# A change to a kernel

A Trainium2 kernel in Tile for eight cores. Each change is traced through the code before it is run; then its result is given, and at the end why.

## The inputs

From the reference program:

~~~python
D_MODEL = 1024
BATCH = 1
SEQ = 256
DEPTH = 1
GRID_W = 64
CTX_LEN = 256
W_CONV = 1024
CONV_K = 31
W_LRU = 1024
LRU_HEADS = 8
LRU_HEAD_DIM = W_LRU // LRU_HEADS
LRU_CONV_K = 4
LRU_C = 8.0
N_GROUPS = 4
EXPERTS_PER_GROUP = 4
N_EXPERTS = N_GROUPS * EXPERTS_PER_GROUP
TOP_K_IN_GROUP = 2
D_EXPERT = 512
EPS = 1e-6
SPLITS = (W_CONV, 2 * W_CONV, 2 * W_CONV + W_LRU, 2 * W_CONV + 2 * W_LRU, 2 * W_CONV + 2 * W_LRU + D_MODEL)
REC0 = 2 * W_CONV + W_LRU
REC1 = 2 * W_CONV + 2 * W_LRU
IN_COLS = 2 * W_CONV + 2 * W_LRU + 2 * D_MODEL
kernel_name = "hybrid_conformer_rglru_hmoe_prefix_block"
~~~

The reference program's inputs, by name, type and shape, before any split over the cores:

~~~text
x: bfloat16 [1, 256, 1024]
c: bfloat16 [1, 1024]
ctx: bfloat16 [1, 256, 1024]
c_ctx: bfloat16 [1024]
w_ada: bfloat16 [1, 1024, 6144]
b_ada: bfloat16 [1, 6144]
g_mix: bfloat16 [1, 1024]
w_in: bfloat16 [1, 1024, 6144]
b_in: bfloat16 [1, 6144]
conv_w: bfloat16 [1, 31, 1024]
conv_b: bfloat16 [1, 1024]
ln_g: bfloat16 [1, 1024]
ln_b: bfloat16 [1, 1024]
w_pa: bfloat16 [1, 1024, 1024]
lru_conv_w: bfloat16 [1, 4, 1024]
lru_conv_b: bfloat16 [1, 1024]
w_r_f: bfloat16 [1, 8, 128, 128]
b_r_f: bfloat16 [1, 8, 128]
w_i_f: bfloat16 [1, 8, 128, 128]
b_i_f: bfloat16 [1, 8, 128]
lam_f: bfloat16 [1, 1024]
w_r_b: bfloat16 [1, 8, 128, 128]
b_r_b: bfloat16 [1, 8, 128]
w_i_b: bfloat16 [1, 8, 128, 128]
b_i_b: bfloat16 [1, 8, 128]
lam_b: bfloat16 [1, 1024]
w_pb: bfloat16 [1, 1024, 1024]
w_o: bfloat16 [1, 1024, 1024]
g_ffn: bfloat16 [1, 1024]
w_grp: bfloat16 [1, 1024, 4]
b_grp: bfloat16 [1, 4]
w_er: bfloat16 [1, 1024, 16]
b_er: bfloat16 [1, 16]
w_gate: bfloat16 [1, 16, 1024, 512]
w_up: bfloat16 [1, 16, 1024, 512]
w_down: bfloat16 [1, 16, 512, 1024]
g_final: bfloat16 [1024]
~~~

## The kernel

This version passes the check below.

~~~python
from concourse import mybir
import concourse.bass as bass
DT = mybir.dt
F32, F16, BF16 = DT.float32, DT.float16, DT.bfloat16
ACT = mybir.ActivationFunctionType
OP = mybir.AluOpType
AX = mybir.AxisListType
ALL = ("core_a", "core_b", "hbm")
G8 = [list(range(8))]
C = 96
EPS = 1e-6
TAPS = 31
def input_shard_spec():
    own = {
        "conv_w": (None, None, ALL),
        "conv_b": (None, ALL),
        "ln_g": (None, ALL),
        "ln_b": (None, ALL),
        "w_pa": (None, None, ALL),
        "lru_conv_w": (None, None, ALL),
        "lru_conv_b": (None, ALL),
        "lam_f": (None, ALL),
        "lam_b": (None, ALL),
        "w_pb": (None, None, ALL),
        "w_o": (None, None, ALL),
        "w_grp": (None, ALL, None),
        "w_er": (None, ALL, None),
        "w_gate": (None, ALL, None, None),
        "w_up": (None, ALL, None, None),
        "w_down": (None, ALL, None, None),
    }
    for s in ("r", "i"):
        for d in ("f", "b"):
            own[f"w_{s}_{d}"] = (None, ALL, None, None)
            own[f"b_{s}_{d}"] = (None, ALL, None)
    return own
def kernel(tc, ins, outs):
    with tc.sbuf_pool(name="sb", bufs=1) as sb, tc.psum_pool(name="ps", bufs=8) as pp:
        with tc.manual_schedule():
            build(tc, ins, outs[0], sb, pp)
def build(tc, ins, out, sb, pp):
    nc = tc.nc
    V, S, T, PL = nc.vector, nc.scalar, nc.tensor, nc.gpsimd
    def t(shape, dt, name, tag=None):
        return sb.tile(shape, dt, name=name, tag=tag or name)
    def bank(name, shape=(128, 512), dt=F32):
        return pp.tile(list(shape), dt, name=name, tag="bank")
    def load(dst, src, after=None, q=nc.sync):
        d = q.dma_start(out=dst, in_=src)
        if after is not None:
            tc.add_manual_dep(d.ins, after.ins.name, mybir.DependencyInfo(mybir.DependencyClass.Sync, mybir.DependencyReason.DATA), reason="keeps the queues free for the exchange")
        return d
    cc_sb = t([128, 2, 8], BF16, "cc_sb")
    pr1 = t([56, 128], BF16, "pr1")
    prA = t([42, 128], BF16, "prA")
    lamc = t([128, 2], BF16, "lamc")
    prC = t([4, 128], BF16, "prC")
    xin = t([128, 4, 1024], BF16, "xin")
    dact = t([128, 4], F32, "dact")
    eps_t = t([128, 1], F32, "eps_t")
    wm = t([128, 512], F16, "wm")
    V.memset(eps_t[:], EPS)
    V.memset(wm[:], 0.0)
    for i, n in enumerate(("lam_f", "lam_b")):
        load(lamc[:, i:i + 1], ins[n][0].rearrange("(p o) -> p o", o=1), q=PL)
    load(cc_sb[:, 0, :], ins["c"][0].rearrange("(p k) -> p k", k=8))
    load(cc_sb[:, 1, :], ins["c_ctx"][:].rearrange("(p k) -> p k", k=8), q=S)
    S.activation(dact[:, 0:1], eps_t[:], ACT.Tanh)
    def load_x(b, q=nc.sync, after=None):
        load(xin[:, b, :], (ins["ctx"] if b < 2 else ins["x"])[0, (b % 2) * 128:(b % 2) * 128 + 128, :], after, q)
    load_x(0, S)
    pid = nc.partition_id()
    wada = ins["w_ada"][0].rearrange("(p k) c -> p k c", k=8)
    wa1 = t([128, 8, 256], BF16, "wa1")
    load(pr1[0:48, :], ins["b_ada"][0].rearrange("(r c) -> r c", c=128), q=S)
    load(prA[35:36, :], ins["lru_conv_b"][:], q=S)
    load(prA[36:42, :], ins["b_in"][0].rearrange("(j c) -> j c", j=6)[:, bass.ds(pid * 128, 128)], q=S)
    load_x(2)
    load_x(3)
    load(wa1[:], wada[:, :, bass.ds(pid * 256, 256)])
    win = ins["w_in"][0].rearrange("(k p) c -> p k c", p=128)
    w_in = [t([128, 8, 128], BF16, f"win{j}") for j in range(6)]
    wa2 = t([128, 8, 512], BF16, "wa2")
    pr3 = t([19, 128], BF16, "pr3")
    xo = t([128, 2, 128], BF16, "xo")
    wr16 = t([128, 20], BF16, "wr16")
    br = t([1, 20], BF16, "br")
    wg_lru = t([128, 4, 128], BF16, "wg_lru")
    wp = {n: t([128, 8, 128], BF16, n) for n in ("w_pb", "w_pa", "w_o")}
    wgt = [t([128, 8, 512], BF16, f"w_gate{e}") for e in range(2)]
    wup = [t([128, 8, 512], BF16, f"w_up{e}") for e in range(2)]
    wdn = [t([128, 4, 1024], BF16, f"wdn{e}") for e in range(2)]
    def load_win(j, after=None):
        load(w_in[j][:], win[:, :, bass.ds(pid * 128 + j * 1024, 128)], after)
    def load_expert(n, e, after=None, ks=(0, 8)):
        w = {"w_gate": wgt, "w_up": wup, "w_down": wdn}[n][e]
        nk = w.shape[1]
        k0, k1 = ks[0], min(ks[1], nk)
        load(w[:, k0:k1, :], ins[n][0, e].rearrange("(k p) f -> p k f", p=128)[:, k0:k1, :], after)
    a1r = t([128, 8, 4], F32, "a1r")
    a2r = t([128, 8, 4], F32, "a2r")
    lbr = t([128, 8, 20], F32, "lbr")
    st2r = t([128, 8, 4], F32, "st2r")
    y_h = [t([128, 8, 128], F16, f"y_all{b}") for b in range(2)]
    s_h = [t([128, 8, 128], F16, f"s_all{b}") for b in range(2)]
    m_h = [t([128, 8, 128], F16, f"m_all{b}") for b in range(2)]
    st5r = t([128, 8, 42], F32, "st5r")
    xs_all = t([128, 8, 256], F16, "xs_all")
    xres = t([128, 8, 32], F16, "xres")
    r6 = [t([128, 8, 128], F16, f"r6{h}") for h in range(2)]
    r6b = t([128, 8, 256], F16, "r6b")
    jr = t([128, 8, 4], F32, "jr")
    o_q = [t([128, 8, 256], BF16, f"o{q}") for q in range(4)]
    dsts = [a1r, a2r, lbr, st2r, *y_h, *s_h, *m_h, st5r, xs_all, xres, *r6, r6b, jr, *o_q]
    with tc.collective(replica_groups=G8, shared_outs=[d[:] for d in dsts], sems=len(dsts)) as cc:
        sem = {id(d): s for d, s in zip(dsts, cc.sems)}
        def gather(dst, src, a2a=False, rows=(0, 128), by_channel=False):
            kw = dict(rearrange="R p S f -> S p R f") if a2a else dict(repeat="R p f -> S p R f")
            if by_channel:
                kw = dict(repeat="R (a k) f -> S (R a) k f", sizes={"k": 8})
            d = dst[rows[0]:rows[1]]
            inc = cc.remote_dma_broadcast_einops(d, src, remote_sem=sem[id(dst)], **kw)
            cc.wait_inc(sem[id(dst)], inc, acquire=[d])
        ones32 = t([128, 128], F32, "ones32")
        V.memset(ones32[:], 1.0)
        id32 = t([128, 128], F32, "id32")
        PL.memset(id32[:], 0.0)
        PL.affine_select(out=id32[:], in_=id32[:], compare_op=OP.not_equal, fill=1.0, base=0, pattern=[[-1, 128]], channel_multiplier=1)
        load(pr1[48:56, :], ins["g_mix"][0].rearrange("(r c) -> r c", c=128), q=PL)
        load(prA[0:31, :], ins["conv_w"][0], q=PL)
        load(prA[31:35, :], ins["lru_conv_w"][0], q=PL)
        for i, n in enumerate(("b_r_f", "b_i_f", "b_r_b", "b_i_b")):
            load(prC[i:i + 1, :], ins[n][0], q=PL)
        cf = t([128, 2, 8], F32, "cf")
        V.tensor_scalar(cf[:], cc_sb[:], scalar1=0.5, scalar2=None, op0=OP.mult)
        id16 = t([128, 128], F16, "id16")
        V.tensor_copy(id16[:], id32[:])
        idb = t([128, 128], BF16, "idb")
        V.tensor_copy(idb[:], id32[:])
        ones16 = t([128, 128], F16, "ones16")
        V.memset(ones16[:], 1.0)
        inv16 = t([128, 1], F16, "inv16")
        V.memset(inv16[:], 1.0 / 1024)
        mhalf = t([128, 4], F32, "mhalf")
        V.memset(mhalf[:], -0.5)
        quarter = t([128, 1], F32, "quarter")
        V.memset(quarter[:], 0.25)
        xrp = t([128, 2, 259], F16, "xrp")
        V.memset(xrp[:, :, 0:2], 0.0)
        V.memset(xrp[:, :, 258:259], 0.0)
        zp = t([128, 4, 94], F16, "zp")
        V.memset(zp[:, :, 0:15], 0.0)
        V.memset(zp[:, :, 79:94], 0.0)
        wbank = bank("wbank")
        def warm(n):
            for _ in range(n):
                T.matmul(wbank[:], wm[:, 0:128], wm[:], start=True, stop=True)
        cth = t([128, 2, 8], F32, "cth")
        S.activation(cth[:], cf[:], ACT.Tanh)
        sc16 = t([128, 8, 2], F16, "sc16")
        V.scalar_tensor_tensor(sc16[:].rearrange("p k v -> p v k"), cth[:], 1.0, cf[:], op0=OP.add, op1=OP.mult)
        ss = t([128, 6], F32, "ss")
        rs = t([128, 4], F32, "rs")
        vs = t([128, 4], F32, "vs")
        dr = t([128, 4, 128], F16, "dr")
        junk = t([128, 2, 1024], F16, "junk")
        def sq_act(b, lo, hi, col):
            S.activation(junk[:, 0, lo:hi], xin[:, b, lo:hi], ACT.Square, accum_out=ss[:, col:col + 1])
        def sq_dve(b, lo, hi, col):
            return V.scalar_tensor_tensor(junk[:, 1, lo:hi], xin[:, b, lo:hi], 1.0, xin[:, b, lo:hi], op0=OP.mult, op1=OP.mult, accum_out=ss[:, col:col + 1])
        lab = t([128, 2], F32, "lab")
        S.activation(lab[:], lamc[:], ACT.Abs)
        lex = t([128, 2], F32, "lex")
        ex = S.activation(lex[:], lab[:], ACT.Exp, scale=-1.0)
        lln = t([128, 2], F32, "lln")
        S.activation(lln[:], lex[:], ACT.Ln, bias=ones32[:, 0:1])
        sq_act(3, 0, 512, 2)
        S.activation(dact[:, 2:3], lln[:, 0:1], ACT.Tanh)
        warm(13)
        load_x(1, after=ex)
        load_win(3, sq_dve(0, 0, 1024, 0))
        lmx = t([128, 2], F32, "lmx")
        V.tensor_scalar(lmx[:], lamc[:], scalar1=-1.0, scalar2=0.0, op0=OP.mult, op1=OP.max)
        sq_dve(2, 0, 1024, 1)
        sp = t([128, 2], F32, "sp")
        V.tensor_add(sp[:], lmx[:], lln[:])
        sq_dve(3, 512, 1024, 4)
        pa1 = bank("pa1")
        for b in range(2):
            for k in range(8):
                e1 = T.matmul(pa1[:, 2 * b:2 * b + 2], wa1[:, k, b * 128:b * 128 + 128], sc16[:, k, :], start=(k == 0), stop=(k == 7))
        a1s = t([128, 4], F32, "a1s")
        V.tensor_copy(a1s[:], pa1[:, 0:4])
        gather(a1r, a1s[:])
        for j in (1, 0):
            load_win(j, e1)
        for i, n in enumerate(("w_r_f", "w_i_f", "w_r_b", "w_i_b")):
            load(wg_lru[:, i, :], ins[n][0, 0])
        load_win(2)
        load(pr3[0:8, :], ins["g_ffn"][0].rearrange("(r c) -> r c", c=128))
        load(pr3[8:16, :], ins["g_final"][:].rearrange("(r c) -> r c", c=128))
        load(pr3[16:17, :], ins["conv_b"][:])
        load(pr3[17:18, :], ins["ln_g"][:])
        load(pr3[18:19, :], ins["ln_b"][:])
        load_win(4)
        load_win(5)
        for n in ("w_pb", "w_pa", "w_o"):
            load(wp[n][:], ins[n][0].rearrange("(p k) c -> p k c", k=8))
        load(xo[:], ins["x"][0].rearrange("(b p) d -> p b d", p=128)[:, :, bass.ds(pid * 128, 128)])
        wr_v, br_v = (w[:].rearrange("p (g c) -> p g c", c=5) for w in (wr16, br))
        load(wr_v[:, :, 0:1], ins["w_grp"][0].rearrange("p (g c) -> p g c", c=1))
        load(wr_v[:, :, 1:5], ins["w_er"][0].rearrange("p (g c) -> p g c", c=4))
        load(br_v[:, :, 0:1], ins["b_grp"][:].rearrange("p (g c) -> p g c", c=1))
        load(br_v[:, :, 1:5], ins["b_er"][:].rearrange("p (g c) -> p g c", c=4))
        load(wa2[:], wada[:, :, bass.ds(pid * 512 + 2048, 512)])
        load_expert("w_gate", 0, ks=(0, 5))
        ptp = bank("ptp", (128, 1024), BF16)
        T.transpose(ptp[:, 128:184], pr1[:], idb[0:56, 0:56])
        ptpA = bank("ptpA", (128, 1024), BF16)
        T.transpose(ptpA[:, 0:42], prA[:], idb[0:42, 0:42])
        warm(7)
        sq_act(1, 0, 512, 3)
        def rstd(c):
            V.tensor_scalar(vs[:, c], ss[:, c], scalar1=1.0 / 1024, scalar2=EPS, op0=OP.mult, op1=OP.add)
            PL.tensor_tensor(out=rs[:, c], in0=vs[:, c], in1=mhalf[:, c], op=OP.pow)
        def diag(b, c, eng=V):
            eng.tensor_scalar(dr[:, b, :], id16[:], scalar1=rs[:, c:c + 1], scalar2=None, op0=OP.mult)
        m4 = t([128, 2], F32, "m4")
        V.tensor_scalar(m4[:], sp[:], scalar1=-4.0, scalar2=None, op0=OP.mult)
        V.tensor_add(ss[:, 2:3], ss[:, 2:3], ss[:, 4:5])
        rstd(slice(1, 3))
        pt1 = t([128, 56], F32, "pt1")
        V.tensor_copy(pt1[:], ptp[:, 128:184])
        sq_dve(1, 512, 1024, 5)
        diag(2, 1)
        diag(3, 2)
        a1 = t([128, 16, 2], F32, "a1")
        V.tensor_add(a1[:], a1r[:].rearrange("p r (b v) -> p (r b) v", v=2), pt1[:, 0:16].unsqueeze(2).broadcast_to([128, 16, 2]))
        V.tensor_add(ss[:, 3:4], ss[:, 3:4], ss[:, 5:6])
        g1 = t([128, 8, 2], F32, "g1")
        V.scalar_tensor_tensor(g1[:], a1[:, 8:16, :], 1.0, pt1[:, 48:56].unsqueeze(2).broadcast_to([128, 8, 2]), op0=OP.add, op1=OP.mult)
        rstd(slice(0, 4, 3))
        ptA = t([128, 42], F32, "ptA")
        V.tensor_copy(ptA[:], ptpA[:, 0:42])
        sh16 = t([128, 8, 2], F16, "sh16")
        V.tensor_copy(sh16[:], a1[:, 0:8, :])
        ptAh = t([128, 2], F32, "ptAh")
        PL.tensor_scalar(ptAh[:], ptA[:, 40:42], scalar1=0.5, scalar2=None, op0=OP.mult)
        pb = bank("pb", (128, 6, 2))
        bj = t([128, 6, 2], F32, "bj")
        def shift(j):
            for k in range(8):
                T.matmul(pb[:, j, :], w_in[j][:, k, :], sh16[:, k, :], start=(k == 0), stop=(k == 7))
            V.tensor_scalar(bj[:, j, :], pb[:, j, :], scalar1=ptA[:, 36 + j:37 + j], scalar2=1.0 if j in (2, 3) else 0.5, op0=OP.add, op1=OP.mult)
        hx = t([128, 8, 512], F16, "hx")
        for q in (1, 0):
            v = 1 - q
            lo = 256 * q
            for kk in range(4):
                tp = bank(f"tp{q}{kk}", (128, 2, 256))
                for k2 in range(2):
                    k = kk * 2 + k2
                    for b in range(2):
                        T.matmul(tp[:, k2, b * 128:b * 128 + 128], xin[:, 2 * q + b, k * 128:k * 128 + 128], dr[:, 2 * q + b, :], start=True, stop=True)
                if kk % 2 == 0:
                    for k in (kk * 2, kk * 2 + 1):
                        S.activation(hx[:, k, lo:lo + 256], tp[:, k % 2, :], ACT.Identity, scale=g1[:, k, v:v + 1])
                else:
                    V.tensor_tensor(hx[:, 2 * kk:2 * kk + 2, lo:lo + 256], tp[:], g1[:, 2 * kk:2 * kk + 2, v:v + 1].broadcast_to([128, 2, 256]), op=OP.mult)
                if (q, kk) == (1, 1):
                    diag(0, 0)
                    diag(1, 3)
            if q == 1:
                shift(3)
        def pcol(i):
            return ptA[:, i:i + 1]
        dg = t([128, 35, 128], BF16, "dg")
        for lo_, hi_ in ((31, 35), (0, 8), (8, 16), (16, 24), (24, TAPS)):
            PL.tensor_tensor(out=dg[:, lo_:hi_, :], in0=idb[:].unsqueeze(1).broadcast_to([128, hi_ - lo_, 128]), in1=ptA[:, lo_:hi_].unsqueeze(2).broadcast_to([128, hi_ - lo_, 128]), op=OP.mult)
        def proj(j, lo, n, ps):
            for k in range(8):
                T.matmul(ps, w_in[j][:, k, :], hx[:, k, lo:lo + n], start=(k == 0), stop=(k == 7))
        pxr = [bank("pxr0"), bank("pxr1")]
        xc = t([128, 512], F16, "xc")
        pv = bank("pv")
        thv = t([128, 256], F32, "thv")
        pu = bank("pu")
        py = bank("py")
        proj(3, 256, 256, pxr[1][:, 0:256])
        S.activation(xrp[:, 1, 2:258], pxr[1][:, 0:256], ACT.Identity, bias=bj[:, 3, 0:1])
        proj(3, 0, 256, pxr[0][:, 0:256])
        V.tensor_scalar(xrp[:, 0, 2:258], pxr[0][:, 0:256], scalar1=bj[:, 3, 1:2], scalar2=None, op0=OP.add)
        def conv4(h):
            p = bank(f"pxc{h}")
            for i in range(4):
                T.matmul(p[:, 0:256], dg[:, 31 + i, :], xrp[:, h, i:i + 256], start=(i == 0), stop=(i == 3))
            return p
        pc1 = conv4(1)
        S.activation(xc[:, 256:512], pc1[:, 0:256], ACT.Identity, bias=pcol(35))
        shift(1)
        pc0 = conv4(0)
        V.tensor_scalar(xc[:, 0:256], pc0[:, 0:256], scalar1=pcol(35), scalar2=None, op0=OP.add)
        proj(1, 256, 256, pv[:, 0:256])
        S.activation(thv[:], pv[:, 0:256], ACT.Tanh, bias=bj[:, 1, 0:1], scale=0.5)
        pts = bank("pts", (128, 1024), BF16)
        T.transpose(pts[:, 128:132], prC[:], idb[0:4, 0:4])
        ptCh = t([128, 4], F32, "ptCh")
        V.tensor_scalar(ptCh[:], pts[:, 128:132], scalar1=0.5, scalar2=None, op0=OP.mult)
        th, a_, bx, e2, sq = {}, {}, {}, {}, {}
        def gate(i):
            pg = bank(f"pg{i}")
            T.matmul(pg[:], wg_lru[:, i, :], xc[:], start=True, stop=True)
            th[i] = t([128, 512], F32, f"th{i}")
            S.activation(th[i][:], pg[:], ACT.Tanh, bias=ptCh[:, i:i + 1], scale=0.5)
        def a_of(d):
            a_[d] = t([128, 512], F32, f"a{d}")
            S.activation(a_[d][:], th[2 * d][:], ACT.Exp, bias=m4[:, d:d + 1], scale=m4[:, d:d + 1])
        def e2_of(d):
            e2[d] = t([128, 512], F32, f"e2{d}")
            PL.tensor_mul(e2[d][:], a_[d][:], a_[d][:])
        def bx_of(d, eng):
            bx[d] = t([128, 512], F16, f"bx{d}")
            eng.scalar_tensor_tensor(bx[d][:], th[2 * d + 1][:], 1.0, xc[:], op0=OP.add, op1=OP.mult)
        gate(0)
        gate(2)
        proj(0, 256, 256, pu[:, 0:256])
        shift(0)
        uh = t([128, 256], F32, "uh")
        V.tensor_scalar(uh[:], pu[:, 0:256], scalar1=0.5, scalar2=bj[:, 0, 0:1], op0=OP.mult, op1=OP.add)
        V.scalar_tensor_tensor(zp[:, :, 15:79], thv[:].rearrange("p (r n) -> p r n", r=4), 1.0, uh[:].rearrange("p (r n) -> p r n", r=4), op0=OP.add, op1=OP.mult)
        proj(2, 256, 256, py[:, 0:256])
        shift(2)
        a_of(0)
        e2_of(0)
        a_of(1)
        e2_of(1)
        gate(1)
        gate(3)
        yg = t([128, 256], F32, "yg")
        y2 = t([128, 256], F32, "y2")
        y3 = t([128, 256], F32, "y3")
        V.tensor_scalar(yg[:], py[:, 0:256], scalar1=bj[:, 2, 0:1], scalar2=None, op0=OP.add)
        V.tensor_mul(y2[:], yg[:], yg[:])
        V.scalar_tensor_tensor(y3[:], y2[:], 1.0 / 0.044715, yg[:], op0=OP.add, op1=OP.mult)
        thy = t([128, 256], F32, "thy")
        S.activation(thy[:], y3[:], ACT.Tanh, scale=0.7978845608028654 * 0.044715)
        pp3 = bank("pp3", (128, 1024), BF16)
        T.transpose(pp3[:, 0:19], pr3[:], idb[0:19, 0:19])
        pt3 = t([128, 19], F32, "pt3")
        V.tensor_copy(pt3[:], pp3[:, 0:19])
        pt3h = t([128, 3], F32, "pt3h")
        V.tensor_scalar(pt3h[:], pt3[:, 16:19], scalar1=0.5, scalar2=None, op0=OP.mult)
        bx_of(0, V)
        bx_of(1, V)
        gy = t([128, 256], F32, "gy")
        PL.tensor_scalar(gy[:], thy[:], scalar1=1.0, scalar2=None, op0=OP.add)
        PL.tensor_mul(gy[:], gy[:], yg[:])
        pz = bank("pz")
        for i in range(TAPS):
            T.matmul(pz[:, 0:256].rearrange("p (r n) -> p r n", r=4), dg[:, i, :], zp[:, :, i:i + 64], start=(i == 0), stop=(i == TAPS - 1))
        for d in range(2):
            sq[d] = t([128, 512], F16, f"sq{d}")
            S.activation(sq[d][:], e2[d][:], ACT.Sqrt, bias=quarter[:], scale=-0.25)
        zc = t([128, 256], F16, "zc")
        zq = t([128, 256], BF16, "zq")
        S.activation(zc[:], pz[:, 0:256], ACT.Identity, bias=pt3[:, 16:17])
        V.tensor_mul(bx[0][:], bx[0][:], sq[0][:])
        PL.tensor_mul(bx[1][:], bx[1][:], sq[1][:])
        e2q = S.activation(zq[:], zc[:], ACT.Square)
        pst = bank("pst")
        for b in range(2):
            T.matmul(pst[:, b:b + 1], zc[:, b * 128:b * 128 + 128], inv16[:], start=True, stop=True)
        for b in range(2):
            T.matmul(pst[:, 2 + b:3 + b], zq[:, b * 128:b * 128 + 128], inv16[:], start=True, stop=True)
        h0, h1 = th[0], th[2]
        st2 = t([128, 4], F32, "st2")
        S.activation(st2[:], pst[:, 0:4], ACT.Identity)
        S.activation(dact[:, 3:4], st2[:, 0:1], ACT.Tanh)
        gather(st2r, st2[:])
        load_expert("w_gate", 0, e2q, ks=(5, 8))
        load_expert("w_up", 0, e2q, ks=(0, 3))
        pzT = bank("pzT", (128, 1024), F16)
        for b in range(2):
            T.transpose(pzT[:, b * 128:b * 128 + 128], zc[:, b * 128:b * 128 + 128], id16[:])
        zS = t([128, 256], F16, "zS")
        S.activation(zS[:], pzT[:, 0:256], ACT.Identity)
        pgab = bank("pgab")
        proj(4, 256, 256, pgab[:, 0:256])
        proj(5, 256, 256, pgab[:, 256:512])
        pbm = bank("pbm", (128, 2, 2))
        for j in (4, 5):
            for k in range(8):
                T.matmul(pbm[:, j - 4, :], w_in[j][:, k, :], sh16[:, k, :], start=(k == 0), stop=(k == 7))
        V.tensor_tensor_scan(h0[:], a_[0][:], bx[0][:], 0.0, op0=OP.mult, op1=OP.add)
        hs = t([128, 256], F32, "hs", tag="thy")
        yb = t([128, 2, 128], F16, "yb")
        mom = t([128, 4], F32, "mom")
        msq = t([128, 2], F32, "msq")
        var = t([128, 2], F32, "var")
        def scan1(b, prev):
            c = slice(256 + b * 128, 384 + b * 128)
            V.tensor_tensor_scan(h1[:, c][:, ::-1], a_[1][:, c][:, ::-1], bx[1][:, c][:, ::-1], prev, op0=OP.mult, op1=OP.add)
        def hs_of(b):
            c = slice(256 + b * 128, 384 + b * 128)
            V.tensor_add(hs[:, b * 128:b * 128 + 128], h0[:, c], h1[:, c])
        def yb_of(b):
            d = V.scalar_tensor_tensor(yb[:, b, :], hs[:, b * 128:b * 128 + 128], 0.5, gy[:, b * 128:b * 128 + 128], op0=OP.mult, op1=OP.mult)
            gather(y_h[b], yb[:, b, :], by_channel=True)
            return d
        V.tensor_tensor_scan(h1[:, 0:256][:, ::-1], a_[1][:, 0:256][:, ::-1], bx[1][:, 0:256][:, ::-1], 0.0, op0=OP.mult, op1=OP.add)
        scan1(1, h1[:, 0:1])
        hs_of(1)
        ey = yb_of(1)
        load_expert("w_up", 0, ey, ks=(3, 4))
        scan1(0, h1[:, 384:385])
        V.tensor_reduce(mom[:], st2r[:].rearrange("p r c -> p c r"), axis=AX.X, op=OP.add)
        hs_of(0)
        V.tensor_mul(msq[:], mom[:, 0:2], mom[:, 0:2])
        V.tensor_sub(var[:], mom[:, 2:4], msq[:])
        lr = t([128, 2], F32, "lr")
        V.tensor_scalar(var[:], var[:], scalar1=0.0, scalar2=EPS, op0=OP.max, op1=OP.add)
        yb_of(0)
        PL.tensor_tensor(out=lr[:], in0=var[:], in1=mhalf[:, 0:2], op=OP.pow)
        zn = t([128, 2, 128], F16, "zn")
        zt = t([128, 256], F32, "zt")
        zh = t([128, 256], F32, "zh", tag="uh")
        s16 = t([128, 2, 128], F16, "s16")
        pzn = {}
        def zn_of(b, eng):
            eng.tensor_scalar(zn[:, b, :], zS[:, b * 128:b * 128 + 128], scalar1=mom[:, b:b + 1], scalar2=lr[:, b:b + 1], op0=OP.subtract, op1=OP.mult)
        zn_of(1, V)
        zn_of(0, V)
        V.scalar_tensor_tensor(bj[:, 4:6, :], pbm[:], 0.5, ptAh[:].unsqueeze(2).broadcast_to([128, 2, 2]), op0=OP.mult, op1=OP.add)
        for b in (1, 0):
            for i in range(2):
                pzn[b, i] = bank(f"pzn{b}{i}", (128, 1024), F16)
                T.transpose(pzn[b, i][:, 0:128], zn[:, b, :], id16[:])
            c = slice(b * 128, b * 128 + 128)
            S.activation(zt[:, c], pzn[b, 0][:, 0:128], ACT.Tanh, bias=pt3h[:, 2:3], scale=pt3h[:, 1:2])
        S.activation(zh[:, 0:128], pzn[0, 1][:, 0:128], ACT.Identity, bias=pt3h[:, 2:3], scale=pt3h[:, 1:2])
        pa2 = bank("pa2")
        for b in range(4):
            for k in range(8):
                T.matmul(pa2[:, 2 * b:2 * b + 2], wa2[:, k, b * 128:b * 128 + 128], sc16[:, k, :], start=(k == 0), stop=(k == 7))
        pxo = bank("pxo", (128, 1024), BF16)
        for b in range(2):
            T.transpose(pxo[:, b * 128:b * 128 + 128], xo[:, b, :], idb[:])
        a2s = t([128, 4], F32, "a2s")
        S.activation(a2s[:], pa2[:, 0:8].rearrange("p (b v) -> p b v", v=2)[:, :, 0], ACT.Identity)
        tha = t([128, 256], F32, "tha")
        thb = t([128, 256], F32, "thb")
        S.activation(thb[:], pgab[:, 256:512], ACT.Tanh, bias=bj[:, 5, 0:1], scale=0.5)
        S.activation(tha[:], pgab[:, 0:256], ACT.Tanh, bias=bj[:, 4, 0:1], scale=0.5)
        S.activation(dact[:, 0:1], zt[:, 0:1], ACT.Sqrt, bias=eps_t[:], scale=0.0)
        def zh_of(b):
            V.tensor_scalar(zh[:, b * 128:b * 128 + 128], pzn[b, 1][:, 0:128], scalar1=pt3h[:, 1:2], scalar2=pt3h[:, 2:3], op0=OP.mult, op1=OP.add)
        def s16_of(b):
            d = V.scalar_tensor_tensor(s16[:, b, :], zt[:, b * 128:b * 128 + 128], 1.0, zh[:, b * 128:b * 128 + 128], op0=OP.add, op1=OP.mult)
            gather(s_h[b], s16[:, b, :], by_channel=True)
            return d
        zh_of(1)
        s16_of(1)
        e3 = s16_of(0)
        gather(a2r, a2s[:])
        load_expert("w_up", 0, e3, ks=(4, 7))
        xt = t([128, 256], F32, "xt", tag="yg")
        V.tensor_copy(xt[:], pxo[:, 0:256])
        wr32 = t([128, 20], F32, "wr32")
        V.tensor_copy(wr32[:], wr16[:])
        br32 = t([1, 20], F32, "br32")
        V.tensor_scalar(br32[:], br[:], scalar1=0.125, scalar2=None, op0=OP.mult)
        a2 = t([128, 32], F32, "a2")
        def a2_of():
            V.tensor_add(a2[:], a2r[:].rearrange("p r b -> p (r b)"), pt1[:, 16:48])
            V.tensor_copy(ow[:, 2:3], a2[:, bass.ds(pid + 8, 1)])
        ow = t([128, 3], F32, "ow")
        shb = t([128, 128], F32, "shb")
        g2 = t([128, 8], F32, "g2")
        pm = [bank(f"pm{b}") for b in range(2)]
        plb = bank("plb")
        mb = t([128, 256], F32, "mb", tag="y3")
        ma = t([128, 256], F32, "ma", tag="y2")
        m16 = t([128, 2, 128], F16, "m16")
        pmb = [bank(f"pmb{b}") for b in range(2)]
        def branch(ps, w, z):
            for k in range(8):
                T.matmul(ps[:, 0:128], wp[w][:, k, :], z[:, k, :], start=(k == 0), stop=(k == 7))
        warm(3)
        branch(pmb[1], "w_pb", y_h[1])
        warm(1)
        branch(pmb[0], "w_pb", y_h[0])
        branch(pm[1], "w_pa", s_h[1])
        branch(pm[0], "w_pa", s_h[0])
        lbs = t([128, 20], F32, "lbs")
        for b in (1, 0):
            c = slice(b * 128, b * 128 + 128)
            V.scalar_tensor_tensor(mb[:, c], thb[:, c], 1.0, pmb[b][:, 0:128], op0=OP.add, op1=OP.mult)
        a2_of()
        for b in (1, 0):
            c = slice(b * 128, b * 128 + 128)
            V.scalar_tensor_tensor(ma[:, c], tha[:, c], 1.0, pm[b][:, 0:128], op0=OP.add, op1=OP.mult)
            e4 = V.tensor_add(m16[:, b, :], ma[:, c], mb[:, c])
            gather(m_h[b], m16[:, b, :], by_channel=True)
            if b == 1:
                V.tensor_scalar(shb[:], ones32[:], scalar1=ow[:, 2:3], scalar2=None, op0=OP.mult)
        T.matmul(plb[:, 0:20], shb[:], wr32[:], start=True, stop=False)
        T.matmul(plb[:, 0:20], ones32[0:1, :], br32[:], start=False, stop=True)
        V.scalar_tensor_tensor(g2[:], a2[:, 16:24], 1.0, pt3[:, 0:8], op0=OP.add, op1=OP.mult)
        V.tensor_scalar(ow[:, 0:1], a2[:, bass.ds(pid, 1)], scalar1=0.5, scalar2=None, op0=OP.mult)
        V.tensor_copy(ow[:, 1:2], g2[:, bass.ds(pid, 1)])
        V.tensor_copy(lbs[:], plb[:, 0:20])
        gather(lbr, lbs[:])
        load_expert("w_up", 0, e4, ks=(7, 8))
        load_expert("w_gate", 1, e4, ks=(0, 5))
        wrg = t([128, 20], F32, "wrg")
        V.tensor_scalar(wrg[:], wr16[:], scalar1=ow[:, 1:2], scalar2=None, op0=OP.mult)
        gfd = t([128, 8, 128], BF16, "gfd", tag="win4")
        for k in range(8):
            V.tensor_scalar(gfd[:, k, :], idb[:], scalar1=pt3[:, 8 + k:9 + k], scalar2=None, op0=OP.mult)
        tri = t([128, 128], F16, "tri")
        PL.affine_select(out=tri[:], in_=ones16[:], compare_op=OP.is_gt, fill=0.0, base=0, pattern=[[1, 128]], channel_multiplier=-1)
        iot = t([128, 3 * C], F16, "iot")
        PL.iota(iot[:], pattern=[[1, 3 * C]], base=1, channel_multiplier=0, allow_small_or_imprecise_dtypes=True)
        warm(3)
        po = [bank(f"po{b}") for b in range(2)]
        prt = bank("prt")
        pxs = bank("pxs", (128, 256), F16)
        x2 = t([128, 256], F32, "x2", tag="gy")
        xs16 = t([128, 256], F16, "xs16")
        xq = t([128, 256], BF16, "xq")
        for b in (1, 0):
            for k in range(8):
                T.matmul(po[b][:, 0:128], wp["w_o"][:, k, :], m_h[b][:, k, :], start=(k == 0), stop=(k == 7))
        cs = [slice(b * 128, b * 128 + 128) for b in range(2)]
        def x2_of(b):
            V.scalar_tensor_tensor(x2[:, cs[b]], po[b][:, 0:128], ow[:, 0:1], xt[:, cs[b]], op0=OP.mult, op1=OP.add)
            S.activation(xq[:, cs[b]], x2[:, cs[b]], ACT.Square)
        def hi(b):
            V.tensor_scalar(xs16[:, cs[b]], x2[:, cs[b]], scalar1=ow[:, 1:2], scalar2=None, op0=OP.mult)
        x2_of(1)
        hi(1)
        x2_of(0)
        hi(0)
        for b in (1, 0):
            c = cs[b]
            T.matmul(prt[:, 21 * b:21 * b + 20], x2[:, c], wrg[:], start=True, stop=True)
            T.matmul(prt[:, 21 * b + 20:21 * b + 21], xq[:, c], ones16[:, 0:1], start=True, stop=True)
            if b == 1:
                T.transpose(pxs[:, c], xs16[:, c], id16[:])
        T.transpose(pxs[:, cs[0]], xs16[:, cs[0]], id16[:])
        xsn = t([128, 256], F16, "xsn")
        x2h = t([128, 256], F16, "x2h")
        PL.tensor_copy(x2h[:], x2[:])
        st5 = t([128, 42], F32, "st5")
        e5 = V.tensor_copy(st5[:], prt[:, 0:42])
        gather(st5r, st5[:])
        S.activation(xsn[:], pxs[:], ACT.Identity)
        gather(xs_all, xsn[:])
        gather(xres, x2h[:].rearrange("p (s n) -> p s n", s=8), a2a=True)
        load_expert("w_gate", 1, e5, ks=(5, 8))
        load_expert("w_up", 1)
        load_expert("w_down", 0)
        for h_ in range(2):
            load(wdn[1][:, :, h_ * 512:h_ * 512 + 512], ins["w_down"][0, 1].rearrange("(k p) f -> p k f", p=128)[:, :, h_ * 512:h_ * 512 + 512])
        lb = t([128, 20], F32, "lb")
        V.tensor_reduce(lb[:], lbr[:].rearrange("p r c -> p c r"), axis=AX.X, op=OP.add)
        lb9 = t([128, 1, 9], F32, "lb9")
        V.tensor_copy(lb9[:, 0, 0:5], lb[:, bass.ds(pid // 2 * 5, 5)])
        V.tensor_copy(lb9[:, 0, 5:9], lb[:, 0:20:5])
        lgr = st5r[:].rearrange("p r (b c) -> p b c r", b=2)
        ssq = t([128, 2], F32, "ssq")
        V.tensor_reduce(ssq[:], lgr[:, :, 20, :], axis=AX.X, op=OP.add)
        rms = t([128, 2], F32, "rms")
        S.activation(rms[:], ssq[:], ACT.Sqrt, bias=eps_t[:], scale=1.0 / 1024)
        S.activation(dact[:, 1:2], rms[:, 0:1], ACT.Exp)
        own9 = t([128, 2, 9], F32, "own9")
        V.tensor_reduce(own9[:, :, 5:9], lgr[:, :, 0:20:5, :], axis=AX.X, op=OP.add)
        V.tensor_reduce(own9[:, :, 0:5], lgr[:, :, bass.ds(pid // 2 * 5, 5), :], axis=AX.X, op=OP.add)
        lo = t([128, 2, 9], F32, "lo")
        V.tensor_tensor(lo[:], lb9[:].broadcast_to([128, 2, 9]), rms[:].unsqueeze(2).broadcast_to([128, 2, 9]), op=OP.mult)
        V.tensor_add(lo[:], lo[:], own9[:])
        lg4 = lo[:, :, 5:9]
        gm = t([128, 2], F32, "gm")
        V.tensor_reduce(gm[:], lg4, axis=AX.X, op=OP.max)
        ahead = t([128, 2, 4, 4], F32, "ahead")
        V.tensor_tensor(ahead[:], lo[:, :, 1:5].unsqueeze(2).broadcast_to([128, 2, 4, 4]), lo[:, :, 1:5].unsqueeze(3).broadcast_to([128, 2, 4, 4]), op=OP.is_gt)
        isg = t([128, 2, 1], F32, "isg")
        V.tensor_tensor(isg[:], lo[:, :, 0:1], gm[:].unsqueeze(2), op=OP.is_ge)
        cnt_ = t([128, 2, 4], F32, "cnt_")
        V.tensor_reduce(cnt_[:], ahead[:], axis=AX.X, op=OP.add)
        mo = t([128, 2, 4], F16, "mo")
        V.scalar_tensor_tensor(mo[:], cnt_[:], 1.5, isg[:].broadcast_to([128, 2, 4]), op0=OP.is_lt, op1=OP.mult)
        r2 = t([128, 2], F32, "r2")
        V.reciprocal(r2[:], rms[:])
        own2 = bass.ds(pid % 2 * 2, 2)
        mown = t([128, 2, 2], F32, "mown")
        V.tensor_copy(mown[:], mo[:, :, own2])
        gd = t([128, 2, 4], F32, "gd")
        V.tensor_sub(gd[:], lg4, gm[:].unsqueeze(2).broadcast_to([128, 2, 4]))
        ge = t([128, 2, 4], F32, "ge")
        V.tensor_mul(ge[:], gd[:], r2[:].unsqueeze(2).broadcast_to([128, 2, 4]))
        S.activation(ge[:], ge[:], ACT.Exp)
        S.activation(dact[:, 0:1], ge[:, 0, 0:1], ACT.Silu)
        warm(13)
        ppos = bank("ppos")
        T.matmul(ppos[:, 0:2], tri[:], mo[:, 0, own2], start=True, stop=True)
        T.matmul(ppos[:, 2:4], tri[:], mo[:, 1, own2], start=True, stop=False)
        T.matmul(ppos[:, 2:4], ones16[:], mo[:, 0, own2], start=False, stop=True)
        warm(5)
        posf = t([128, 2, 2], F32, "posf")
        V.scalar_tensor_tensor(posf[:], ppos[:, 0:4].rearrange("p (b e) -> p b e", b=2), 1.0, mown[:], op0=OP.add, op1=OP.mult)
        def slot_mat(p, name, scale):
            pm_ = t([128, 2, 2, C], F16, f"{name}{p}", tag=name)
            for b in range(2):
                for e in range(2):
                    (PL if p == 0 and (b, e) == (1, 1) else V).tensor_scalar(pm_[:, b, e, :], iot[:, p * C:p * C + C], scalar1=posf[:, b, e:e + 1], scalar2=scale(b, e), op0=OP.is_equal, op1=OP.mult)
            return pm_
        def gather_mat(p):
            return slot_mat(p, "P", lambda b, e: r2[:, b:b + 1])
        P0 = gather_mat(0)
        def most_of():
            lga = t([128, 2, 20], F32, "lga")
            for b in range(2):
                V.tensor_reduce(lga[:, b, :], lgr[:, b, 0:20, :], axis=AX.X, op=OP.add)
            for b in range(2):
                V.scalar_tensor_tensor(lga[:, b, :], lb[:], rms[:, b:b + 1], lga[:, b, :], op0=OP.mult, op1=OP.add)
            pen = t([128, 2, 4], F32, "pen")
            V.tensor_scalar(pen[:], gd[:], scalar1=0.0, scalar2=-3e38, op0=OP.is_lt, op1=OP.mult)
            em = t([128, 2, 16], F32, "em")
            V.tensor_add(em[:].rearrange("p b (g e) -> p b g e", g=4), lga[:].rearrange("p b (g c) -> p b g c", c=5)[:, :, :, 1:5], pen[:].unsqueeze(3).broadcast_to([128, 2, 4, 4]))
            top = t([128, 2, 8], F32, "top")
            for b in range(2):
                V.max(top[:, b, :], em[:, b, :])
            mask = t([128, 2, 16], F16, "mask")
            V.tensor_tensor(mask[:], em[:], top[:, :, 1:2].broadcast_to([128, 2, 16]), op=OP.is_ge)
            return mask
        def weights():
            gs = t([128, 2], F32, "gs")
            V.tensor_reduce(gs[:], ge[:], axis=AX.X, op=OP.add)
            two = t([128, 2, 4], F32, "two")
            V.scalar_tensor_tensor(two[:], cnt_[:], 1.5, lo[:, :, 1:5], op0=OP.is_lt, op1=OP.mult)
            hg = t([128, 2], F32, "hg")
            V.reciprocal(hg[:], gs[:])
            tsum = t([128, 2], F32, "tsum")
            V.tensor_reduce(tsum[:], two[:], axis=AX.X, op=OP.add)
            V.tensor_scalar(hg[:], hg[:], scalar1=0.5, scalar2=None, op0=OP.mult)
            lead = t([128, 2, 4], F32, "lead")
            V.scalar_tensor_tensor(lead[:], lo[:, :, 1:5], 2.0, tsum[:].unsqueeze(2).broadcast_to([128, 2, 4]), op0=OP.mult, op1=OP.subtract)
            V.tensor_mul(lead[:], lead[:], r2[:].unsqueeze(2).broadcast_to([128, 2, 4]))
            tl = t([128, 2, 4], F32, "tl")
            S.activation(tl[:], lead[:], ACT.Tanh, scale=0.5)
            cb = t([128, 2, 2], F32, "cb")
            V.scalar_tensor_tensor(cb[:], tl[:, :, own2], 1.0, hg[:].unsqueeze(2).broadcast_to([128, 2, 2]), op0=OP.add, op1=OP.mult)
            return cb
        st = {}
        def moe_front(p, pm_):
            hm = t([128, 8, 2 * C], F16, f"hm{p}", tag="hx")
            for k in range(8):
                ph = bank(f"ph{p}_{k}")
                for b in range(2):
                    T.matmul(ph[:, 0:2 * C], xs_all[:, k, b * 128:b * 128 + 128], pm_[:, b].rearrange("p e c -> p (e c)"), start=(b == 0), stop=(b == 1))
                if k % 2 == 0:
                    V.tensor_scalar(hm[:, k, :], ph[:, 0:2 * C], scalar1=a2[:, 8 + k:9 + k], scalar2=None, op0=OP.add)
                else:
                    S.activation(hm[:, k, :], ph[:, 0:2 * C], ACT.Identity, bias=a2[:, 8 + k:9 + k])
            return hm
        def scatter_mat(p):
            return slot_mat(p, "Pc", lambda b, e: st["cb"][:, b, e:e + 1])
        def moe_back(p, hm, mats, write, late=None):
            pgu, ac = {}, []
            for e in range(2):
                for w, nm in ((wgt, "g"), (wup, "u")):
                    ps = bank(f"p{nm}{p}{e}", (128, 4, 128))
                    pgu[nm, e] = ps
                    for f in range(4):
                        if "pc" not in pgu and (e, nm, f) == (0, "g", 1):
                            pgu["pc"] = mats()
                        for k in range(8):
                            T.matmul(ps[:, f, 0:C], w[e][:, k, f * 128:f * 128 + 128], hm[:, k, e * C:e * C + C], start=(k == 0), stop=(k == 7))
                sg = t([128, 4, C], F32, f"sg{p}{e}", tag=("win0", "win2")[e])
                S.activation(sg[:], pgu["g", e][:, :, 0:C], ACT.Silu)
                if e == 1 and late is not None:
                    late()
                a = t([128, 4, C], F16, f"ac{p}{e}", tag=f"ac{e}")
                V.tensor_mul(a[:], sg[:], pgu["u", e][:, :, 0:C])
                ac.append(a)
            y16 = []
            for e in range(2):
                yy = t([C, 1024], F16, f"yy{p}{e}", tag=("win3", "win1")[e])
                for h_ in range(2):
                    pd = bank(f"pd{p}{e}{h_}")
                    for f in range(4):
                        T.matmul(pd[0:C, :], ac[e][:, f, :], wdn[e][:, f, h_ * 512:h_ * 512 + 512], start=(f == 0), stop=(f == 3))
                    if h_ == 0:
                        V.tensor_copy(yy[:, 0:512], pd[0:C, :])
                    else:
                        S.activation(yy[:, 512:1024], pd[0:C, :], ACT.Identity)
                y16.append(yy)
                if e == 0:
                    pS = bank(f"pS{p}", (128, 2, 256), F16)
                    for e_ in range(2):
                        for b in range(2):
                            T.transpose(pS[0:C, e_, b * 128:b * 128 + 128], pgu["pc"][:, b, e_, :], id16[:])
                    Sm = t([C, 2, 256], F16, f"Sm{p}", tag="Sm")
                    V.tensor_copy(Sm[:], pS[0:C])
            for k in range(8):
                pq = bank(f"pq{p}_{k}")
                for e in range(2):
                    T.matmul(pq[:, 0:256], y16[e][:, k * 128:k * 128 + 128], Sm[:, e, :], start=(e == 0), stop=(e == 1))
                write(k, pq[:, 0:256])
        hm0 = moe_front(0, P0)
        acc = t([128, 2, 8, 4, 32], F16, "acc", tag="junk")
        def write0(k, ps):
            o = acc[:, k // 4, :, k % 4, :]
            if k % 2 == 0:
                V.tensor_scalar(o, ps.rearrange("p (s n) -> p s n", s=8), scalar1=a2[:, 24 + k:25 + k], scalar2=None, op0=OP.mult)
            else:
                S.activation(o, ps.rearrange("p (s n) -> p s n", s=8), ACT.Identity, scale=a2[:, 24 + k:25 + k])
            if k % 4 == 3:
                gather(r6[k // 4], acc[:, k // 4].rearrange("p s k n -> p s (k n)"), a2a=True)
        cnti = t([1, 1], mybir.dt.int32, "cnti")
        def mats0():
            st["cb"] = weights()
            pc0 = scatter_mat(0)
            mask = most_of()
            st["mask"] = mask
            return pc0
        def late0():
            mask = st["mask"]
            pcn = bank("pcn")
            T.matmul(pcn[0:1, 0:16], ones16[:, 0:1], mask[:, 0, :], start=True, stop=False)
            T.matmul(pcn[0:1, 0:16], ones16[:, 0:1], mask[:, 1, :], start=False, stop=True)
            cnt = t([1, 1], F32, "cnt")
            V.tensor_reduce(cnt[:], pcn[0:1, 0:16], axis=AX.X, op=OP.max)
            V.tensor_copy(cnti[:], cnt[:])
        moe_back(0, hm0, mats0, write0, late0)
        of = t([128, 256], BF16, "of")
        def final(arm):
            xrf = xres[:].rearrange("p k n -> p (k n)")
            pf = [bank(f"pf{arm}{h}") for h in range(2)]
            pss = bank(f"pss{arm}")
            pyo = [bank(f"pyo{arm}{i}") for i in range(2)]
            xf16 = t([128, 8, 32], F16, f"xf16{arm}", tag="xf16")
            xfq = t([128, 8, 32], BF16, f"xfq{arm}", tag="xfq")
            late = [[r6b[:, r, h * 128:h * 128 + 128] for r in range(8)] if arm else [] for h in range(2)]
            for h in range(2):
                T.matmul(pf[h][:, 0:128], id16[:], xrf[:, h * 128:h * 128 + 128], start=True, stop=False)
            for h in range(2):
                parts = late[h] + [r6[h][:, r, :] for r in range(8)]
                for n, z in enumerate(parts):
                    T.matmul(pf[h][:, 0:128], id16[:], z, start=False, stop=(n == len(parts) - 1))
                ks = slice(4 * h, 4 * h + 4)
                S.activation(xfq[:, ks, :].rearrange("p k n -> p (k n)"), pf[h][:, 0:128], ACT.Square)
                V.tensor_copy(xf16[:, ks, :].rearrange("p k n -> p (k n)"), pf[h][:, 0:128])
            for h in range(2):
                for q in range(4):
                    for k in range(4 * h, 4 * h + 4):
                        T.matmul(pss[32 * q:32 * q + 32, 0:1], xfq[:, k, :], ones16[:, 0:1], start=(k == 0), stop=(k == 7))
                for k in range(4 * h, 4 * h + 4):
                    q = k // 2
                    T.matmul(pyo[k % 2][32 * q:32 * q + 32, 0:128], xf16[:, k, :], gfd[:, k, :], start=True, stop=True)
            rfl = t([128, 1], F32, f"rfl{arm}", tag="rfl")
            S.activation(rfl[:], pss[:, 0:1], ACT.Sqrt, bias=eps_t[:], scale=1.0 / 1024)
            rf = t([128, 1], F32, f"rf{arm}", tag="rf")
            V.reciprocal(rf[:], rfl[:])
            V.tensor_scalar(of[:, 0:128], pyo[0][:, 0:128], scalar1=rf[:], scalar2=None, op0=OP.mult)
            S.activation(of[:, 128:256], pyo[1][:, 0:128], ACT.Identity, scale=rf[:])
        S.activation(dact[:, 2:3], eps_t[:], ACT.Sqrt)
        most = nc.values_load(cnti[0:1, 0:1], min_val=0, max_val=256)
        with tc.If(most > C, preferred_fallthrough_block=False) as overflow:
            accx = t([128, 8, 256], F32, "accx", tag="xin")
            accb = t([128, 8, 8, 32], F16, "accb", tag="wa1")
            def write1(k, ps):
                V.tensor_scalar(accx[:, k, :], ps, scalar1=a2[:, 24 + k:25 + k], scalar2=None, op0=OP.mult)
            def write2(k, ps):
                V.scalar_tensor_tensor(accb[:, :, k, :], ps.rearrange("p (s n) -> p s n", s=8), a2[:, 24 + k:25 + k], accx[:, k, :].rearrange("p (s n) -> p s n", s=8), op0=OP.mult, op1=OP.add)
            for p, wr in ((1, write1), (2, write2)):
                moe_back(p, moe_front(p, gather_mat(p)), lambda: scatter_mat(p), wr)
            gather(r6b, accb[:].rearrange("p s k n -> p s (k n)"), a2a=True)
            final(1)
        with overflow.Else():
            final(0)
        gather(jr, a1s[:])
        for q in range(4):
            gather(o_q[q], of[32 * q:32 * q + 32, :], rows=(32 * q, 32 * q + 32))
    od = out[0].rearrange("(r t) (q c) -> q t r c", t=32, q=4)
    for q in range(4):
        eng = nc.sync if q % 2 == 0 else nc.scalar
        eng.dma_start(out=od[q], in_=o_q[q][32 * q:32 * q + 32])
~~~

## The check

Each version is built for the chip and then run in the instruction-level simulator with its race detector on. The run must end, and the outputs must be finite and agree with the reference within bounds. A version can fail by a data race, a semaphore race, a deadlock, NaN or inf, wrong values, a read of memory that it has not written, or a refusal by the build. The simulator fills memory that was never written with NaN and refuses most reads of bytes that still belong to an earlier tile. Tile gives a tile its slot at its first write; tiles of one tag take their slots in the order in which the code first writes them, while other ready work may be reordered; a deadlock over slots is found when the kernel is built.

## Change 1, to the kernel above

~~~diff
--- before.py
+++ after.py
@@ -378,7 +378,6 @@
         S.activation(dact[:, 3:4], st2[:, 0:1], ACT.Tanh)
         gather(st2r, st2[:])
         load_expert("w_gate", 0, e2q, ks=(5, 8))
-        load_expert("w_up", 0, e2q, ks=(0, 3))
         pzT = bank("pzT", (128, 1024), F16)
         for b in range(2):
             T.transpose(pzT[:, b * 128:b * 128 + 128], zc[:, b * 128:b * 128 + 128], id16[:])
@@ -391,6 +390,13 @@
         for j in (4, 5):
             for k in range(8):
                 T.matmul(pbm[:, j - 4, :], w_in[j][:, k, :], sh16[:, k, :], start=(k == 0), stop=(k == 7))
+        pa2 = bank("pa2")
+        for b in range(4):
+            for k in range(8):
+                T.matmul(pa2[:, 2 * b:2 * b + 2], wa2[:, k, b * 128:b * 128 + 128], sc16[:, k, :], start=(k == 0), stop=(k == 7))
+        pxo = bank("pxo", (128, 1024), BF16)
+        for b in range(2):
+            T.transpose(pxo[:, b * 128:b * 128 + 128], xo[:, b, :], idb[:])
         V.tensor_tensor_scan(h0[:], a_[0][:], bx[0][:], 0.0, op0=OP.mult, op1=OP.add)
         hs = t([128, 256], F32, "hs", tag="thy")
         yb = t([128, 2, 128], F16, "yb")
@@ -410,17 +416,16 @@
         V.tensor_tensor_scan(h1[:, 0:256][:, ::-1], a_[1][:, 0:256][:, ::-1], bx[1][:, 0:256][:, ::-1], 0.0, op0=OP.mult, op1=OP.add)
         scan1(1, h1[:, 0:1])
         hs_of(1)
+        V.tensor_reduce(mom[:], st2r[:].rearrange("p r c -> p c r"), axis=AX.X, op=OP.add)
         ey = yb_of(1)
-        load_expert("w_up", 0, ey, ks=(3, 4))
-        scan1(0, h1[:, 384:385])
-        V.tensor_reduce(mom[:], st2r[:].rearrange("p r c -> p c r"), axis=AX.X, op=OP.add)
-        hs_of(0)
         V.tensor_mul(msq[:], mom[:, 0:2], mom[:, 0:2])
         V.tensor_sub(var[:], mom[:, 2:4], msq[:])
         lr = t([128, 2], F32, "lr")
         V.tensor_scalar(var[:], var[:], scalar1=0.0, scalar2=EPS, op0=OP.max, op1=OP.add)
+        scan1(0, h1[:, 384:385])
+        PL.tensor_tensor(out=lr[:], in0=var[:], in1=mhalf[:, 0:2], op=OP.pow)
+        hs_of(0)
         yb_of(0)
-        PL.tensor_tensor(out=lr[:], in0=var[:], in1=mhalf[:, 0:2], op=OP.pow)
         zn = t([128, 2, 128], F16, "zn")
         zt = t([128, 256], F32, "zt")
         zh = t([128, 256], F32, "zh", tag="uh")
@@ -438,13 +443,6 @@
             c = slice(b * 128, b * 128 + 128)
             S.activation(zt[:, c], pzn[b, 0][:, 0:128], ACT.Tanh, bias=pt3h[:, 2:3], scale=pt3h[:, 1:2])
         S.activation(zh[:, 0:128], pzn[0, 1][:, 0:128], ACT.Identity, bias=pt3h[:, 2:3], scale=pt3h[:, 1:2])
-        pa2 = bank("pa2")
-        for b in range(4):
-            for k in range(8):
-                T.matmul(pa2[:, 2 * b:2 * b + 2], wa2[:, k, b * 128:b * 128 + 128], sc16[:, k, :], start=(k == 0), stop=(k == 7))
-        pxo = bank("pxo", (128, 1024), BF16)
-        for b in range(2):
-            T.transpose(pxo[:, b * 128:b * 128 + 128], xo[:, b, :], idb[:])
         a2s = t([128, 4], F32, "a2s")
         S.activation(a2s[:], pa2[:, 0:8].rearrange("p (b v) -> p b v", v=2)[:, :, 0], ACT.Identity)
         tha = t([128, 256], F32, "tha")
@@ -462,7 +460,7 @@
         s16_of(1)
         e3 = s16_of(0)
         gather(a2r, a2s[:])
-        load_expert("w_up", 0, e3, ks=(4, 7))
+        load_expert("w_up", 0, e3, ks=(0, 4))
         xt = t([128, 256], F32, "xt", tag="yg")
         V.tensor_copy(xt[:], pxo[:, 0:256])
         wr32 = t([128, 20], F32, "wr32")
@@ -485,10 +483,11 @@
         def branch(ps, w, z):
             for k in range(8):
                 T.matmul(ps[:, 0:128], wp[w][:, k, :], z[:, k, :], start=(k == 0), stop=(k == 7))
-        warm(3)
+        warm(1)
         branch(pmb[1], "w_pb", y_h[1])
         warm(1)
         branch(pmb[0], "w_pb", y_h[0])
+        warm(2)
         branch(pm[1], "w_pa", s_h[1])
         branch(pm[0], "w_pa", s_h[0])
         lbs = t([128, 20], F32, "lbs")
@@ -510,8 +509,8 @@
         V.tensor_copy(ow[:, 1:2], g2[:, bass.ds(pid, 1)])
         V.tensor_copy(lbs[:], plb[:, 0:20])
         gather(lbr, lbs[:])
-        load_expert("w_up", 0, e4, ks=(7, 8))
-        load_expert("w_gate", 1, e4, ks=(0, 5))
+        load_expert("w_up", 0, e4, ks=(4, 8))
+        load_expert("w_gate", 1, e4, ks=(0, 2))
         wrg = t([128, 20], F32, "wrg")
         V.tensor_scalar(wrg[:], wr16[:], scalar1=ow[:, 1:2], scalar2=None, op0=OP.mult)
         gfd = t([128, 8, 128], BF16, "gfd", tag="win4")
@@ -557,7 +556,7 @@
         S.activation(xsn[:], pxs[:], ACT.Identity)
         gather(xs_all, xsn[:])
         gather(xres, x2h[:].rearrange("p (s n) -> p s n", s=8), a2a=True)
-        load_expert("w_gate", 1, e5, ks=(5, 8))
+        load_expert("w_gate", 1, e5, ks=(2, 8))
         load_expert("w_up", 1)
         load_expert("w_down", 0)
         for h_ in range(2):
~~~

### Trace

1. Hunks in the diff's order, facts only.
 - H1: drops `load_expert("w_up", 0, e2q, ks=(0, 3))`; touches `wup[0]` and the sync queue.
 - H2: `pa2` (32 matmuls from `wa2`, `sc16`) and `pxo` (2 transposes of `xo`) now follow the `pbm` loop; touches tag "bank".
 - H3: the `mom` reduce moves before `yb_of(1)`; the `w_up` (3,4) load goes; `msq`, `var` precede `scan1(0, ...)`; the Pool `pow` into `lr` precedes `hs_of(0)` and `yb_of(0)`.
 - H4: the old `pa2`/`pxo` block goes.
 - H5: the `w_up` load after `e3` becomes (0,4).
 - H6: `warm(3)` becomes `warm(1)`, and a `warm(2)` is added after branch `pmb[0]`.
 - H7: `w_up` after `e4` becomes (4,8); `w_gate` 1 becomes (0,2).
 - H8: `w_gate` 1 after `e5` becomes (2,8).

2. Is every expert weight slice still loaded? `w_up` 0: (0,4) and (4,8) cover k = 0..7 once each. `w_gate` 1: (0,2) and (2,8) cover 0..7. `w_gate` 0 keeps (0,5) and (5,8). `w_up` 1 and `w_down` use the default. In `load_expert`, `min(ks[1], nk)` gives 4, 8, 2, 8 with `nk` = 8. The readers `wup[0][:, k, ...]` and `wgt[1][:, k, ...]` in `moe_back` come after all of these in the code, and no slice is missing or written twice.

3. What waits vanish with the removed loads? The `e2q` wait of the (0,3) load and the `ey` wait of the (3,4) load. The weight tiles have their own tags, so no earlier tile's readers were protected by those waits. `e2q` still serves the `w_gate` (5,8) load. `ey` is assigned and unused, which is harmless Python. `e3` comes from `s16_of(0)` and is defined before H5; `e4` comes from the loop's last trip, b = 0, before H7; `e5` precedes H8.

4. Can the sync queue block something that `e3`, `e4` or `e5` needs? The loads those producers need, `wp`, `xo`, `wr16`, `br` and `wa2`, were issued after `e1` and before `w_gate` 0 (0,5), all ahead of the e3-gated load. The only loads behind the gates are expert weights, which are read in `moe_back` and so after `e5`. No circular wait forms.

5. Does early `pa2` read anything unwritten? `wa2` is loaded by `load(wa2[:], wada[...])` and `sc16` is written by V near the start. `xo` is loaded before the router weights and `idb` is written early. None of those tags is reused before this point; of the ada weights only "wa1" is given to a later tile (`accb`). TensorE now stalls earlier if `wa2` arrives late, but that DMA depends on nothing later on TensorE. The transposes write BF16 from BF16 into a BF16 bank as before, and each is 128 wide. The `pa2` groups run one after another in one bank, columns 0:2, 2:4, 4:6, 6:8; a later `start=True` clears bits and not data, as the Trainium skill's PSUM page says, and no closed group accumulates again.

6. Do eight banks suffice, or does the new order close a cycle? `wbank` lives to the last `warm`, so seven remain. Before `pz`, the earlier banks have readers already issued: `pb` ends at `shift(2)`, `py` at `yg`, `pg3` at `th3`, `pp3` at `pt3`. New first-write order: `pz`, `pst`, `pzT`, `pgab`, `pbm`, `pa2`, `pxo`. With `wbank` that is exactly 8 even if nothing of these has been released.
 - `pzn[1,0]` can take the slot of `pz`, last read by `zc` on S.
 - `pzn[1,1]` can take that of `pst`, last read by `st2`; `pzn[0,0]` that of `pzT`, last read by `zS`.
 - `pzn[0,1]` is the tight one: live are `wbank`, `pgab`, `pa2`, `pxo` and three `pzn`, seven in all, and the eighth must be `pbm`'s.

7. Does the release of `pbm` depend on `pzn[0,1]`? Its reader is `V.scalar_tensor_tensor(bj[:, 4:6, :], pbm[:], ...)`, issued on V after `zn_of(1)` and `zn_of(0)` and before any V read of a `pzn`. Its inputs are `pbm` and `ptAh`, both earlier. The V instructions before it need `zS`, `mom`, `lr`, scans and `hs`; none needs a `pzn`. So TensorE waits for that V instruction and V proceeds.

8. The next banks are `pmb[1]`, `pmb[0]`, `pm[1]`, `pm[0]`, `plb`. Slots come free through S (`zt` twice, `zh`, `a2s`, `thb`, `tha`) and V (`zh_of(1)`, the `xt` copy). S reads `pzn[1,0]`, `pzn[0,0]`, `pzn[0,1]`, `pa2`, `pgab` in that order, none waiting for a `pmb`. V reaches `xt` after `s16_of(0)`, which needs `zt` and `zh`, and only later reads `pmb` in `mb`. By `plb` the live set is at most `wbank`, two `pmb`, two `pm` and `plb`: six. The sequence drains.

9. H3 in V order: `scan1(1, h1[:, 0:1])`, `hs_of(1)`, `mom`, `yb_of(1)`, `msq`, `var`, `var` clamp, `scan1(0, h1[:, 384:385])`, `hs_of(0)`, `yb_of(0)`. `scan1(1)` writes columns 384:512, so column 384 exists before `scan1(0)` reads it; `scan1(0)` writes 256:384 before `hs_of(0)` adds them. `mom` is written before `msq` and `var`. The tiles `mom`, `msq` and `var` are allocated above, and `lr` is allocated before the Pool `pow`, which comes before `zn_of`.

10. Could `mom` earlier on V deadlock across cores? It needs all cores' `st2r`. Each core sends `st2` after `pst`, which needs `zc`, `zq`, `pz` and `zp`; V wrote `zp` long before. No send of `st2` waits for `y_h[1]` or for the moved `mom`. The gathers keep their code order `st2r`, `y_h[1]`, `y_h[0]`, `s_h[1]`, `s_h[0]`, `a2r`, with one semaphore per destination, so no count changes.

11. Pool's `pow` reads SBUF `var` and `mhalf`, legal for an engine without PSUM access. `var` is finished by the V clamp before it; the dependency is a cross-engine one that Tile guards. V's next work, `scan1(0)` and `hs_of(0)`, does not touch `var` or `lr`. `zn_of` reads `lr` as a pointer scalar afterwards, again tracked. No overwrite is in flight.

12. Warm counts: 1+1+2 against 3+1. All write `wbank` with start and stop set, in TensorE order, and nothing reads the result. The tags `thy`, `uh`, `yg` keep their first-write order: `hs` after `gy` consumed `thy`, `zh` after `zp` consumed `uh`, `xt` after the `gy` product consumed `yg`.

13. Forecast: the change is a reordering with full weight coverage and no lost guard. The riskiest place is `pzn[0,1]`, which uses the eighth bank; the V read of `pbm` into `bj[:, 4:6, :]`, independent of any `pzn`, closes it. No fault was found on the printed lines, so the version should pass.

Verdict before the run: it passes the check (chance of passing: 91 in 100).

### Result

The version passed the check.

## Why change 1 passed

A near version read memory that it had not written, or went out of bounds:

~~~text
concourse.bass_interp.WorkerFailure: Worker process crashed during simulation: 2 (exit code 1), 3 (exit code 1), 4 (exit code 1), 5 (exit code 1), 6 (exit code 1), 7 (exit code 1), 8 (exit code 1)
Worker 2 raised RuntimeError: Attempt to read data for sbuf tensor w_up0_150 (id: 33) accessed memory that's uninitialized
(The other workers' errors are in this exception's `raised`, and on stderr.)
~~~

From that version to this one:

~~~diff
--- before.py
+++ after.py
@@ -461,5 +461,5 @@
         e3 = s16_of(0)
         gather(a2r, a2s[:])
-        load_expert("w_up", 0, e3, ks=(0, 3))
+        load_expert("w_up", 0, e3, ks=(0, 4))
         xt = t([128, 256], F32, "xt", tag="yg")
         V.tensor_copy(xt[:], pxo[:, 0:256])
~~~

The place that could break most easily is the coverage of `wup[0]`. The change takes out the `w_up` loads gated by `e2q` with `ks=(0, 3)` and by `ey` with `ks=(3, 4)`, so the later loads must take over those slices. `load_expert("w_up", 0, e3, ks=(0, 4))` brings k = 0 to 3 and `load_expert("w_up", 0, e4, ks=(4, 8))` brings k = 4 to 7: eight slices, each once.

The reader is `T.matmul(ps[:, f, 0:C], w[e][:, k, f * 128:f * 128 + 128], ...)` in `moe_back`, with k from 0 to 7.

The near version differs in one number, `ks=(0, 3)`. It loads 0, 1, 2 and 4 to 7; nothing writes slice 3. The message names `w_up0_150` as accessed while uninitialized, which is that tile. It does not name the instruction; the likely one is the first `"u"` group of expert 0 at k = 3. Worker 2's text is printed; the errors of workers 3 to 8 are not.

The deciding rule comes from the check: a version can fail by a read of memory that it has not written. Tile orders a read behind the writes that come before it in the code; it cannot supply a missing one. In the passing kernel before the change, `ks` of (0, 3), (3, 4), (4, 7) and (7, 8) covered the same eight slices.

On a chip. No chip run of this version is shown, and a pass in the simulator leaves that open.

The trace in hindsight. The forecast was right. Step 2 decided it: "(0,4) and (4,8) cover k = 0..7 once each", the count that the near version misses by one slice. Its `w_gate` 1 count, (0,2) and (2,8), also adds to eight.

Two steps say too much, and neither carries the verdict. Step 2 says that `w_down` uses the default of `load_expert`; that is so for `load_expert("w_down", 0)` only, while `wdn[1]` comes by two plain `load` calls of 512 columns each, which cover all its k. Step 6 says that the eighth bank "must be `pbm`'s"; in the code `zt` for b = 1 reads `pzn[1,0]` before `pzn[0,1]` is first written and needs nothing of `pbm`, so that slot may come free as well.

The pass settles, for the build and simulator, the doubts of steps 6 to 8 about eight banks with `pa2` and `pxo` moved up, and of steps 9 to 11 about the earlier `mom` and `pow`. Step 7's line holds on recount: the V read of `pbm` into `bj[:, 4:6, :]` precedes every V read of a `pzn`. No step rested on a left-out line.

To carry over. When a tile's load is split into slices and the pieces are moved or merged, list the ranges of all remaining loads against the reader's loop: a dropped piece must be taken up by another piece's bounds.
